# A change to a kernel

A Trainium2 kernel in raw Bass. Each change is traced through the code before it is run; then its result is given, and at the end why.

## The inputs

From the reference program:

~~~python
D_MODEL = 2048
BATCH = 1
SEQ = 256
DEPTH = 1
CHUNK = 64
HEAD_DIM = 128
N_HEADS_SB = 8
N_HEADS_CA = 8
W_SB = N_HEADS_SB * HEAD_DIM
W_CA = N_HEADS_CA * HEAD_DIM
LEFT_CHUNKS = 8
BAND = (LEFT_CHUNKS + 1) * CHUNK
REL_CLIP = 128
N_REL = REL_CLIP + CHUNK
Q_BLOCK = 128
D_FF = -(-8 * D_MODEL // (3 * 256)) * 256
D_PLE = 256
EPS = 1e-6
NEG = -1e30
IN_COLS = 3 * W_SB + 3 * W_CA + 2 * D_MODEL
DEPTH_2 = 2
N_MEM = 256
SC_WIDTH = 1024
SC_KERNEL = 3
SSD_HEADS = 32
SSD_HEAD_DIM = 64
SSD_WIDTH = SSD_HEADS * SSD_HEAD_DIM
SSD_STATE = 128
SSD_GROUPS = 4
SSD_CONV = 4
SSD_CHUNK = 128
SSD_CONV_DIM = SSD_WIDTH + 2 * SSD_GROUPS * SSD_STATE
DT_MIN = 0.001
DT_MAX = 0.1
MLA_HEADS = 16
MLA_Q_RANK = 768
MLA_KV_RANK = 512
MLA_NOPE = 128
MLA_ROPE = 64
MLA_V = 128
MLA_WIDTH = MLA_HEADS * MLA_V
ROPE_THETA = 10000.0
MEM_HEADS = 4
MEM_HEAD_DIM = 128
MEM_WIDTH = MEM_HEADS * MEM_HEAD_DIM
EVEN_IN = sum(EVEN_SPLITS)
EVEN_OUT = SC_WIDTH + SSD_WIDTH + MEM_WIDTH
def setup_inputs(seed=0):
    out = dict(first_inputs(seed))
    for name, value in second_inputs(seed + 1).items():
        if name != "x":
            out[name + "_2"] = value
    return out
def setup_inputs(seed=0):
    import zlib
    import numpy as np
    out = dict(_drawn_inputs(seed))
    spreads = {}
    factors = {'g_ple': 5.52,
     'mem_norm_w_2': 8.0,
     'ssd_conv_b_2': 6.653,
     'mem_k0_2': 3.869,
     'mem_v0_2': 3.078,
     'norm1_w_2': 6.241,
     'mla_q_norm_w_2': 8.0,
     'mla_kv_norm_w_2': 8.0,
     'mem_k1_2': 3.312}
    for name, (base, spread) in spreads.items():
        noise = np.random.default_rng([zlib.crc32(name.encode()), seed]).standard_normal(out[name].shape)
        drawn = base * np.exp(spread * noise) if base else spread * noise
        out[name] = __import__('jax').numpy.asarray(drawn.astype(out[name].dtype))
    for name, factor in factors.items():
        out[name] = (out[name] * factor).astype(out[name].dtype)
    return out
~~~

## The kernel

This version passes the check below. Parts that the changes do not touch are left out, as marked.

~~~python
from contextlib import ExitStack
import numpy as np
import concourse.bass as bass
from concourse import mybir
F32 = mybir.dt.float32
F32R = mybir.dt.float32r
I32 = mybir.dt.int32
ALU = mybir.AluOpType
ACT = mybir.ActivationFunctionType
AX = mybir.AxisListType
P = 128
TOK = 256
TH = TOK // P
D = 2048
NBW = 512
# ... lines 16 to 67 left out
    def times(self, n, plus=0):
        if isinstance(self.i, int):
            return n * (self.k + self.i * self.per) + plus
        return self.i * (n * self.per) + (n * self.k + plus)
# ... lines 72 to 82 left out
def program(nc, io, ctx):
    stream = io["stream"]
    base = (nc.sbuf_base + 63) // 64 * 64
    def place(name, shape, dt, at):
        return nc.alloc_sbuf_tensor_at(name, shape, dt, offset=base + at)
    def sem(name):
        return ctx.enter_context(nc.semaphore(name))
    def dram(name, shape):
        return nc.dram_tensor(name, shape, F32, kind="Internal").ap()
    K = 1024
# ... lines 93 to 95 left out
    AT, WD = 48 * K, 80 * K
    END = WD + 88 * K
# ... lines 98 to 101 left out
    x_t = pair("x_t", 16, AT)
# ... lines 103 to 106 left out
    ple_t = pair("ple_t", 2, END + 32 * K - 256)
    x3_t = pair("x3_t", 16, WD)
    tile = [place(f"tile{s}", [P, TH, NBW], F32, END + 4 * K * s) for s in range(2)]
    xin = [place(f"xin{s}", [P, TH, NBW], F32, END + 8 * K + 4 * K * s) for s in range(2)]
    junk = place("junk", [P, TH * NBW], F32, END + 16 * K)
    ident = place("ident", [P, P], F32, END + 20 * K)
    gain = place("gain", [P, P], F32, END + 20 * K + 512)
    past = place("past", [P, 3 * P], F32, END + 21 * K)
    stat = place("stat", [P, 64], F32, END + 23 * K)
    rstd = place("rstd", [P, 64], F32, END + 23 * K + 256)
    expo = place("expo", [P, 2], F32, END + 23 * K + 512)
    total = place("total", [P, 32], F32, END + 23 * K + 576)
    mean = place("mean", [P, 32], F32, END + 23 * K + 704)
    T0 = WD + 32 * K
    HEAD_AT = (T0, T0 + 3 * K, WD + 76 * K, WD + 79 * K)
    qk_b = [place(f"qk_b{s}", [P, TOK // SQ, 2 * SQ], F32, at) for s, at in enumerate(HEAD_AT)]
    v_h = [place(f"v_h{s}", [P, TH, HD], F32, at + 2 * K) for s, at in enumerate(HEAD_AT)]
    qk_t = [place(f"qk_t{s}", [P, 2 * TOK], F32, T0 + 6 * K + 2 * K * s) for s in range(2)]
    mem_c = place("mem_c", [P, 16, TOK], F32, T0)
    x_c = [place(f"x_c{n}", [P, 4, TOK], F32, T0 + (16 + 4 * n) * K if n < 3 else T0) for n in range(4)]
    H3 = 3 * P
    kinds = ("sb", "ca")
    z = {k: place(f"z_{k}", [P, H3], F32, T0 + 10 * K + 1536 * n) for n, k in enumerate(kinds)}
    prob = {k: place(f"prob_{k}", [P, H3], F32, T0 + 13 * K + 1536 * n) for n, k in enumerate(kinds)}
    keep = place("keep", [P, H3], F32, T0 + 16 * K)
    drop = place("drop", [P, H3], F32, T0 + 18 * K)
    left = place("left", [P, H3], F32, T0 + 20 * K)
    p_t = [place(f"p_t{s}", [P, H3], F32, T0 + 22 * K + 1536 * s) for s in range(2)]
    sm = place("sm", [P, 8], F32, T0 + 29 * K)
    e_rows = place("e_rows", [8, H3], F32, T0 + 30 * K)
    bias = place("bias", [P, 8, H3], F32, T0 + 32 * K)
    gates = [place(f"gates{s}", [P, 2, TH, NBW], F32, WD + 64 * K + 8 * K * s) for s in range(2)]
    h_b = place("h_b", [P, TOK // SQ, P], F32, END + 4 * K)
    h_t = place("h_t", [P, 4 * TOK], F32, END + 16 * K)
    r_b = place("r_b", [P, TOK // SQ, P], F32, END + 27 * K)
    r_t = place("r_t", [P, 4 * TOK], F32, END + 36 * K - 256)
    part = place("part", [P, 2, TH, NBW], F32, WD + 80 * K)
    g_half = place("g_half", [P, TH, NBW], F32, END + 8 * K)
    g_sig = place("g_sig", [P, TH, NBW], F32, END + 12 * K)
    pl_row = place("pl_row", [P, TH, TOK], F32, END + 30 * K - 256)
    pl_out = place("pl_out", [P, 4, TH, NBW], F32, WD + 40 * K)
    gf_row = place("gf_row", [P, D], F32, WD + 56 * K)
    pl_sig = place("pl_sig", [P, TH, NBW], F32, WD + 64 * K)
    x_raw = place("x_raw", [P, TH, NBW], F32, WD + 68 * K)
    z_t = pair("z_t", 28, WD + 32 * K)
    lat_t = pair("lat_t", 10, WD)
    o_t = pair("o_t", 20, WD + 20 * K)
    def row_of(at, *items):
        out = []
        for name, shape, dt in items:
            out.append(place(name, shape, dt, at))
            at += (int(np.prod(shape[1:])) * 4 + 31) // 32 * 32
        return out
    XT = END + 24 * K
    (col2, rowb, inv, posi, ones, tri, scal, posf, a_exp, dtz, dts, d_a, acum, e_ac, d_end, g_ss, g_ms, g_r,
     bm_t, cbm, zt, yb) = row_of(
        XT, ("col2", [P, 144], F32), ("rowb", [P, 96], F32), ("inv", [P, 32], F32), ("posi", [P, 2], I32),
# ... lines 164 to 181 stand in the diff
        mbuf.append(row_of(at, *[(f"m{n}_{name}", shape, F32) for name, shape in (
            ("qkv", [P, 4, TH, HD]), ("qk_t", [P, 2 * TOK]), ("prob", [P, 2 * TOK]), ("p_t", [P, 2 * TOK]),
            ("y", [P, TH, HD]), ("th", [P, TH, HD]), ("sm", [P, 8]))]))
    SETS = ((AT + 16 * K, AT + 20 * K, AT + 24 * K, AT + 28 * K), (END + 8 * K, XT + 7 * K, XT + 3 * K, END + 12 * K))
    set_b = [[place(f"set{n}_b{x}", [P, TOK // SQ, P], F32, at[x]) for x in range(2)] for n, at in enumerate(SETS)]
    set_t = [[place(f"set{n}_t{x}", [P, 4, TOK], F32, at[2 + x]) for x in range(2)] for n, at in enumerate(SETS)]
    mqkv = [[mbuf[0][0]], [mbuf[1][0], place("m1_qkv_b", [P, 4, TH, HD], F32, XT + 10 * K)]]
    sc_in, sc_cv, sc_y, sc_u, sc_w = row_of(
        AT, ("sc_in", [P, TOK // SQ, 4, P], F32), ("sc_cv", [P, 4, TOK], F32), ("sc_y", [P, 4 * TOK], F32),
        ("sc_u", [P, 4, TOK], F32), ("sc_w", [P, 4, TOK], F32))
    lat, = row_of(WD + 20 * K, ("lat", [P, TH, 1344], F32))
    ybuf, = row_of(WD, ("ybuf", [P, TH, D], F32))
    (kr, cosn, sinn, ang, ang2, ang3, lz0, lz1, lp0, lp1, lpt0, lpt1) = row_of(
        WD + 73 * K, ("kr", [P, TH, 64], F32), ("cosn", [P, TH, 64], F32), ("sinn", [P, TH, 64], F32),
        ("ang", [P, TH, 64], F32), ("ang2", [P, TH, 64], F32), ("ang3", [P, TH, 64], F32),
        ("lz0", [P, H3], F32), ("lz1", [P, H3], F32), ("lp0", [P, H3], F32), ("lp1", [P, H3], F32),
        ("lpt0", [P, H3], F32), ("lpt1", [P, H3], F32))
    lz, lp, lpt = (lz0, lz1), (lp0, lp1), (lpt0, lpt1)
    kr_pad = place("kr_pad", [P, TH, 192], F32, WD + 76 * K)
    kr_t = place("kr_t", [P, 2, TOK], F32, END + 16 * K)
    lqk, q_b, lrope0 = row_of(
        XT + 3 * K, ("lqk", [P, 2, 2, TOK], F32), ("q_b", [P, TOK // SQ, 2 * SQ], F32), ("lrope0", [P, TH, P], F32))
    k_b = place("k_b", [P, TOK // SQ, 2 * SQ], F32, WD + 86 * K)
    lv = [place(f"lv{n}", [P, TH, HD], F32, XT + at * K) for n, at in enumerate((14, 10, 11))]
    lrope = (lrope0, place("lrope1", [P, TH, P], F32, WD + 74 * K + 512))
    lr0, lr1, lsm, rswap = row_of(
        WD + 60 * K, ("lr0", [P, TOK], F32), ("lr1", [P, TOK], F32),
        ("lsm", [P, 16], F32), ("rswap", [P, TH, P], F32))
    lr = (lr0, lr1)
    causal = place("causal", [P, H3], F32, END + 21 * K)
    lat_junk = place("lat_junk", [P, 2560], F32, XT + 3 * K)
    o_b = place("o_b", [P, TOK // SQ, P], F32, END + 8 * K)
    o_r = place("o_r", [P, 4 * TOK], F32, END + 12 * K)
    zgt = place("zgt", [P, TH, NBW], F32, WD + 64 * K)
    res, fin = row_of(WD + 60 * K, ("res", [P, 4, TH, NBW], F32), ("fin", [P, D], F32))
    acc = [ctx.enter_context(nc.psum_tensor(f"acc{n}", [P, NBW], F32)) for n in range(4)]
    turn = [ctx.enter_context(nc.psum_tensor(f"turn{n}", [P, NBW], F32)) for n in range(2)]
    ps_s = ctx.enter_context(nc.psum_tensor("ps_s", [P, NBW], F32))
    ps_y = ctx.enter_context(nc.psum_tensor("ps_y", [P, NBW], F32))
    d_mem = dram("d_mem", (TOK, 4 * NBW))
    d_in = dram("d_in", (TOK, W_IN1))
    d_x = [dram(f"d_x{n}", (TOK, D)) for n in range(3)]
    d_h = dram("d_h", (TOK, NBW))
    d_e = dram("d_e", (8, 4 * P))
    d_skew = dram("d_skew", (P, 8, 4 * P))
    d_ev = dram("d_ev", (TOK, 10240))
    d_ac = dram("d_ac", (TH, 32 * P))
# ... lines 229 to 242 left out
    H_MOVES = 16 + 4 * 16
    MEM_C = ((0, 1), (1, 2), (2, 4), (4, 6), (6, 8))
    mem_in = [sem(f"mem_in{n}") for n in range(3)]
    cols_in = sem("cols_in")
    act_moved = sem("act_moved")
    blocks_in, heads_in = sem("blocks_in"), sem("heads_in")
    OUT_MOVES, RES_MOVES = 16 + 4 * 16, 4 * 16
    BLOCKS = {"out": 0, "mix": 0, "ffo": 4, "gate": 8, "eout": 12}
    turned = sem("turned")
    turn_hi = sem("turn_hi")
    turn_lo = sem("turn_lo")
    squared = sem("squared")
    sum_ready = sem("sum_ready")
    mean_ready = sem("mean_ready")
    rstd_ready = sem("rstd_ready")
    zeroed = sem("zeroed")
    const_ready = sem("const_ready")
    mask_ready = sem("mask_ready")
    pe_once = sem("pe_once")
    act_once = sem("act_once")
    ones_ready = sem("ones_ready")
    e_built = sem("e_built")
    bias_in, bias_ready = sem("bias_in"), sem("bias_ready")
    at_loaded = [sem(f"at_loaded{s}") for s in range(4)]
    AT_LOADS = 4 * 80
    at_qk = sem("at_qk")
    at_scores, at_z = sem("at_scores"), sem("at_z")
    at_abs, at_exp0, at_keep = sem("at_abs"), sem("at_exp0"), sem("at_keep")
    at_drop, at_scan, at_left = sem("at_drop"), sem("at_scan"), sem("at_left")
    at_max, at_exp, at_inv = sem("at_max"), sem("at_exp"), sem("at_inv")
    at_prob = {k: sem(f"at_prob_{k}") for k in ("sb", "ca")}
    at_pt_ps, at_pt = sem("at_pt_ps"), sem("at_pt")
    at_y_ps, at_y_hi, at_y_lo = sem("at_y_ps"), sem("at_y_hi"), sem("at_y_lo")
    gates_in = [sem(f"gates_in{s}") for s in range(2)]
    gates_sig = sem("gates_sig")
    ff_mul = sem("ff_mul")
    ple_lo = sem("ple_lo")
    late_in = sem("late_in")
    pl_mul, pl_sum = sem("pl_mul"), sem("pl_sum")
    small_in = sem("small_in")
    cc = sem("cc")
    dt_v, dt_out = sem("dt_v"), sem("dt_out")
    m_loaded = [sem(f"m_loaded{s}") for s in range(2)]
    sets_in = sem("sets_in")
    m_qk, m_scores, m_max, m_max2, m_exp, m_inv, m_pt_ps, m_pt = (
        sem(f"m_{n}") for n in ("qk", "scores", "max", "max2", "exp", "inv", "pt_ps", "pt"))
    m_y_ps, m_zs, m_y, m_yt_ps, m_hi, m_lo = (
# ... lines 290 to 296 stand in the diff
    s_gm, s_gr, s_tile = (sem(f"s_{n}") for n in ("gm", "gr", "tile"))
    c_in, c_u, c_th, c_zs, c_w, c_ut, c_wt, c_conv, c_y, c_hi, c_lo = (
        sem(f"c_{n}") for n in ("in", "u", "th", "zs", "w", "ut", "wt", "conv", "y", "hi", "lo"))
    lat_ms, lat_r, lat_ps, lat_hi, lat_lo = (sem(f"lat_{n}") for n in ("ms", "r", "ps", "hi", "lo"))
    r_step, r_kr = sem("r_step"), sem("r_kr")
    l_rot, l_qr_ps, l_qk, l_qr, l_scores, l_z, l_max, l_exp, l_inv, l_pt_ps, l_pt, l_y_ps, l_y = (
        sem(f"l_{n}") for n in ("rot", "qr_ps", "qk", "qr", "scores", "z", "max", "exp", "inv",
                                "pt_ps", "pt", "y_ps", "y"))
    l_rp = sem("l_rp")
    l_zs, l_tile = sem("l_zs"), sem("l_tile")
    fin_mul = sem("fin_mul")
    fin_ready, fin_act, fin_out = sem("fin_ready"), sem("fin_act"), sem("fin_out")
    TURN = {"mem": 0, "x": 4, "mix": 8, "ffn": 12, "ffo": 16, "ple": 27, "x3": 31,
            "sy": 35, "x4": 39, "oy": 43}
    STORED = {"mem": 0, "win": 2, "mix": 12, "ffo": 14, "gate": 16, "l2": 18,
              "sc": 24, "eout": 28, "omem": 30, "uq": 31, "ukv": 34, "oout": 38}
    LOADED = {"mem": 0, "x": 2, "mix": 4, "ffo": 6, "gate": 8, "eout": 10, "oout": 12}
    def blk(stage, b, i=0, nb=2):
        return At(B0[stage] + b, i, nb)
    def natural(a):
        return a.rearrange("p (c b i) -> p c b i", c=4, i=SQ)
    def regrouped(a, on=True):
        return a.rearrange("p (b c i) -> p c b i", b=4, i=SQ) if on else natural(a)
    def res_tile(stage, units, b, k, step):
        n, at = divmod(b * units + k - RES_AT[stage][step], units)
        return n - 1 if at == 0 and 1 <= n <= (3 if stage == "ffo" else 4) else None
    def moved_blocks(stage, b):
        return OUT_MOVES * 3 + RES_MOVES * (BLOCKS[stage] + b + 1)
    def written(b):
        return b.times(1, 3)
    block = ctx.enter_context(nc.Block())
    @block.sync
    def _(sp):
        def load(u):
            sp.wait_ge(lo_ready, u.times(1, 1))
            sp.dma_start(raw[:, u.slot, :], stream[bass.ds(u.times(1), 1), :, :].rearrange("a p n -> p (a n)"))\
              .then_inc(raw_landed[u.slot], 16)
        def load_mem_c(n):
            w = slice(2 * MEM_C[n][0], 2 * MEM_C[n][1])
            if n >= 3:
                sp.wait_ge(mem_in[n % 3], 16)
            sp.dma_start(mem_c[:, w, :], io["mem_cols"][:, w, :]).then_inc(mem_in[n % 3], 16)
        load_mem_c(0)
        for u in range(RING):
            load(At(u))
            load_mem_c(u + 1)
        with sp.Fori(0, N_UNITS // RING - 1) as i:
# ... lines 344 to 355 left out
    def _(pool):
        def load_tile(src, b, slot, value):
            for s_, v_ in value:
                pool.wait_ge(s_, v_)
            pool.dma_start(xin[slot][:, :, :], src[:, :, bass.ds(b.times(NBW), NBW)])\
                .then_inc(xin_landed[slot], 16)
        def store_tile(dst, b, slot, s_, v_):
            pool.wait_ge(s_, v_)
# ... lines 364 to 481 left out
        def residual(stage, old, new, ready, turns):
            for b in range(2):
                load_tile(halves(old), At(b), b, [])
            for b in range(4):
                s_, v_ = ready(b)
                store_tile(halves(new), At(b), b % 2, s_, v_)
# ... lines 488 to 571 left out
        def sc_pair(i, last):
            g = At(1 + i)
            if not last:
                pool.wait_ge(s_silu, g.times(1))
                load_u(g)
            store_block(ev_v, "sc", 2 * i, 0, At(12 + 2 * i), 0)
            if not last:
                pool.wait_ge(s_y, g.times(1))
# ... lines 580 to 582 left out
            if last:
                pool.wait_ge(s_y, 4)
# ... lines 585 to 587 left out
            pool.tensor_tensor(g_r[:, :], g_ms[:, :], expo[:, :], ALU.pow).then_inc(s_gr, 1)
# ... lines 589 to 684 left out
    def _(pe):
        def unit(u, src, chunk, bank, first, last, width=NBW):
# ... lines 687 to 745 left out
        for _ in range(AHEAD):
            nc.tensor.matmul(ps_s[:, 0:TOK], ones[:, 0:P], ones[:, :], start=True, stop=True)
# ... lines 748 to 759 left out
        def attend(p, i):
            for j in range(4):
                J, m, s, kind = At(j, i, 4), At(j // 2, i, 2), j % 2, ("sb", "ca")[j % 2]
                if p == HEAD_AT_UNIT[j] + 1:
# ... lines 764 to 766 left out
                    nc.tensor.matmul(ps_s[:, 0:P], q[:, 0:P], k[:, 0:P], start=True, stop=True)
                    nc.tensor.matmul(ps_s[:, P:H3], q[:, P:TOK], k, start=True, stop=True)\
# ... lines 769 to 776 left out
                if p == HEAD_AT_UNIT[j] + 6:
# ... lines 778 to 780 left out
                    nc.tensor.matmul(ps_y[:, 0:TOK], v_h[j][:, 0, :], p_t[s][:, 0:TOK],
                                     start=True, stop=False)
                    nc.tensor.matmul(ps_y[:, P:TOK], v_h[j][:, 1, :], p_t[s][:, TOK:H3],
# ... lines 784 to 797 left out
        for c in range(2):
            for t in range(TH):
                mm = nc.tensor.transpose(ps_s[:, (2 * c + t) * P:(2 * c + t + 1) * P],
# ... lines 801 to 813 left out
        before = residual("mix", m_t, 8, TURN["mix"], TURN["ffn"], (sums_out, B0["mix"] + 3 + 3),
                          lambda: turn_tile(At(TURN["mix"] + 3), tile[0], tile_ready, 6))
# ... lines 816 to 832 left out
        before = residual("ffo", ff_t, 22, TURN["ffo"], TURN["ple"], (sums_out, B0["ffo"] + 3 + 3), None)
# ... lines 834 to 837 left out
        before = residual("gate", x_t, 8, TURN["ple"], TURN["x3"], (tile_ready, 4 + 3 + 3), before)
        def mem_job(n, J, p):
            _, _, pr_, pt_, y_, th_, sm_ = mbuf[n]
            qkv_ = mqkv[n][J.k % len(mqkv[n])]
            if p == 1:
# ... lines 843 to 846 left out
                for t in range(TH):
                    mm = nc.tensor.matmul(ps_s[:, t * TOK:(t + 1) * TOK], set_t[n][0][:, j % 4, t * P:(t + 1) * P],
# ... lines 849 to 857 left out
            if p == 5:
# ... lines 859 to 864 left out
                for t in range(TH):
                    for k in range(2):
                        mm = nc.tensor.matmul(ps_y[:, t * P:(t + 1) * P], pt_[:, (2 * k + t) * P:(2 * k + t + 1) * P],
                                              qkv_[:, 2, k, :], start=k == 0, stop=k == 1)
                mm.then_inc(m_y_ps, 1)
            if p == 7:
                pe.wait_ge(m_y, J.times(1, 1))
                for t in range(TH):
                    mm = nc.tensor.transpose(ps_y[:, TOK + t * P:TOK + (t + 1) * P], y_[:, t, :], ident[:, :])
# ... lines 874 to 881 left out
                    if turns is not None:
                        source(turns, k)
                    if beside:
                        beside(units * b + k)
                    unit(At(U0[stage] + units * (b0 + b) + k, i, 2 * units), src, chunk + UCH * k, n.k % 2,
                         k == 0, k == units - 1)
        opening_pair("ein", x3_t, TURN["x3"])
        for i in range(4):
            pair_of("ein", 2, i, 1, 8, x3_t, 0, lambda p: mem_job(0, At(0, i, 1), p - 6))
        u = At(U0["dt"])
        pe.wait_ge(lo_ready, u.times(1, 1 + RING))
        pe.wait_ge(m_lo, 5)
        for c in range(16):
            w = slice(64 * c, 64 * c + 64)
            for x in range(2):
                mm = nc.tensor.matmul(ps_y[0:64, 0:TOK], w_hi[:, u.slot, w], x3_t[x][:, c, :],
                                      start=c == 0 and x == 0, stop=c == 15 and x == 1)
        mm.then_inc(unit_used, 1)
        def time_steps(p):
            if p == 1:
                pe.wait_ge(dt_v, 1)
                for t in range(TH):
                    for part in range(2):
                        mm = nc.tensor.matmul(ps_y[:, TOK + 32 * t:TOK + 32 * t + 32], dt_t[:, t * P:(t + 1) * P],
                                              ident[0:64, 32 * part:32 * part + 32], start=part == 0, stop=part == 1)
                mm.then_inc(pe_once, 1)
            if p == 5:
                pe.wait_ge(dt_v, 4)
                pe.wait_ge(mask_ready, 2)
                nc.tensor.matmul(ps_y[:, 64:128], tri[:, :], d_a[:, :], start=True, stop=True)
                nc.tensor.matmul(ps_y[:, 128:192], ones[:, 0:P], d_a[:, :], start=True, stop=True)\
                    .then_inc(pe_once, 1)
            if p == 7:
                pe.wait_ge(dt_v, 5)
                nc.tensor.transpose(ps_s[0:64, 0:P], acum[:, :], ident[:, :]).then_inc(pe_once, 1)
        pair_of("ez", 0, 0, 0, 8, x3_t, 0, time_steps)
        def ssd(p, g):
            n = At(g)
            if p == 7:
                pe.wait_ge(dt_v, 7)
                pe.wait_ge(s_yb, n.times(1, 1))
                pe.wait_ge(s_silu, n.times(1, 1))
                turn_rows([cv[:, c, t * P:(t + 1) * P] for t in range(TH) for c in range(4)]).then_inc(s_xt, 1)
                nc.tensor.transpose(ps_s[:, 0:P], cv[:, 4, 0:P], ident[:, :])
                for t in range(TH):
                    w = slice(t * P, (t + 1) * P)
                    mm = nc.tensor.matmul(ps_s[:, (1 + t) * P:(2 + t) * P], cv[:, 4, w], cv[:, 5, w],
# ... lines 929 to 936 stand in the diff
                pe.wait_ge(s_state, n.times(1, 1))
                for t in range(TH):
                    for h in range(HG):
                        w = slice(h * SP_, (h + 1) * SP_)
                        for half in range(2):
                            r = slice(half * SP_, (half + 1) * SP_)
# ... lines 943 to 949 stand in the diff
                    pe.wait_ge(s_tile, n + 1)
                    pe.wait_ge(turn_lo, 2 * (TURN["sy"] + n) + h + 2)
                    for c in range(2):
                        for t in range(TH):
                            at = (2 * h + c) * P
                            mm = nc.tensor.transpose(ps_y[:, (c * TH + t) * P:(c * TH + t + 1) * P],
                                                     yb[:, t, at:at + P], ident[:, :])
                    mm.then_inc(turned, 1)
        def sc_beside(p, g):
            ssd(p, g)
            if g:
                turn_group(p, g - 1)
        for g in range(4):
            pair_of("sc", 2 * g, 0, 0, 8, x3_t, 0, lambda p: sc_beside(p, g))
        for q, (b, k) in enumerate(EOUT_ORDER):
            if k == 0:
                pe.wait_ge(sums_out, B0["eout"] + b + 1)
            turn_group(q, 3)
            if q == 6:
                pe.wait_ge(turn_lo, 2 * TURN["x4"] + 2)
                pe.wait_ge(m_lo, 5)
            if q in (20, 24):
                pe.wait_ge(c_lo, q // 4 - 4)
            unit(At(U0["eout"] + q), z_t, UCH * k, (B0["eout"] + b) % 2, k == 0, k == 13)
        for b in range(2, 4):
            pe.wait_ge(sums_out, B0["eout"] + b + 1)
            for k in range(14):
                unit(At(U0["eout"] + 14 * b + k), z_t, UCH * k, (B0["eout"] + b) % 2, k == 0, k == 13)
        opening_pair("olow", x_t, TURN["x4"], OLW)
        pe.wait_ge(sums_out, B0["olow"] + 3)
        for k in range(8):
            unit(At(U0["olow"] + 16 + k), x_t, UCH * k, 0, k == 0, k == 7, OLW)
        def latents(h):
            if h == 0:
                pe.wait_ge(sums_out, B0["olow"] + 2 + 3)
            pe.wait_ge(lat_lo, h + 1)
            for c in range(2):
                for t in range(TH):
                    at = (2 * h + c) * P
                    mm = nc.tensor.transpose(turn[h % 2][:, (c * TH + t) * P:(c * TH + t + 1) * P],
                                             lat[:, t, at:at + P], ident[:, :])
            mm.then_inc(lat_ps, 1)
        def omem_beside(p):
            if p in (2, 4, 6, 8, 10):
                latents(p // 2 - 1)
            if p == 14:
                pe.wait_ge(r_kr, 1)
                for a in range(2):
                    at = 64 * (1 - a)
                    for t in range(TH):
                        mm = nc.tensor.transpose(ps_s[:, (a * TH + t) * P:(a * TH + t + 1) * P],
# ... lines 1001 to 1021 left out
        def latent_heads(p):
            if p == 0:
                mem_job(1, At(7), 7)
            for J in range(16):
# ... lines 1026 to 1033 left out
                if q == 1:
# ... lines 1035 to 1038 left out
                    for out, qw, kw in ((ps_s[:, 0:P], slice(0, P), slice(0, P)),
                                        (ps_s[:, P:H3], slice(P, TOK), slice(0, TOK))):
# ... lines 1041 to 1050 left out
                if q == 4:
# ... lines 1052 to 1055 left out
                    nc.tensor.matmul(ps_y[:, 0:P], lpt[s][:, 0:P], v[:, 0, :], start=True, stop=True)
                    nc.tensor.matmul(ps_y[:, P:TOK], lpt[s][:, P:TOK], v[:, 0, :],
                                     start=True, stop=False)
                    nc.tensor.matmul(ps_y[:, P:TOK], lpt[s][:, TOK:H3], v[:, 1, :],
# ... lines 1060 to 1089 left out
    def _(act):
# ... lines 1091 to 1195 left out
        def attend(p, i):
            for j in range(4):
# ... lines 1198 to 1209 left out
                if p == HEAD_AT_UNIT[j] + 6:
                    act.wait_ge(at_y_ps, J.times(1, 3))
                    head = At(j // 2 + 8 * s, i, 2)
                    nc.scalar.activation(y_t[0][:, bass.ds(head.times(1), 1), :].rearrange("p c t -> p (c t)"),
                                         ps_y[:, 0:TOK], ACT.Copy).then_inc(at_y_hi, 1)
# ... lines 1215 to 1233 left out
        nc.scalar.activation(ple_t[0][:, :, :].rearrange("p c t -> p (c t)"), ps_s[:, :], ACT.Copy)\
            .then_inc(act_once, 1)
        def residual(stage, units, turns, dst, g, col, count, ready, before, gate=None):
# ... lines 1237 to 1272 left out
        before = residual("mix", 8, TURN["ffn"], x_t, 32, 16, 8, from_sums("mix"),
                          at_turn(lambda: high(At(TURN["mix"] + 3), m_t, At(3))))
# ... lines 1275 to 1296 left out
        before = residual("ffo", 22, TURN["ple"], x_t, 48, 24, 12, from_sums("ffo"),
                          lambda k: high_ffn(10, 0) if k == 8 else None)
# ... lines 1299 to 1314 left out
        before = residual("gate", 8, TURN["x3"], x3_t, 64, 40, 16, lambda b: (tile_ready, 4 + b + 3),
                          before, ple_gate)
# ... lines 1317 to 1323 left out
        def mem_job(n, J, p, dst, chunk):
            _, qk_, pr_, pt_, y_, th_, sm_ = mbuf[n]
            qkv_ = mqkv[n][J.k % len(mqkv[n])]
            if p == 2:
# ... lines 1328 to 1333 left out
                for t in range(TH):
                    last = nc.scalar.activation(pr_[:, t * TOK:(t + 1) * TOK], ps_s[:, t * TOK:(t + 1) * TOK],
# ... lines 1336 to 1338 left out
            if p == 7:
                act.wait_ge(m_yt_ps, J.times(1, 1))
                nc.scalar.activation(dst[0][:, bass.ds(chunk, 1), :].rearrange("p c t -> p (c t)"),
                                     ps_y[:, TOK:2 * TOK], ACT.Copy, scale=0.5).then_inc(m_hi, 1)
# ... lines 1343 to 1388 left out
        def ssd(p, g):
            n, i, last_group = At(g), g, g == 3
            if p == 0:
                act.wait_ge(s_ut, n.times(1, 1))
                for c in range(6):
                    ch = At(c + 4 * g) if c < 4 else At(12 + 4 * (c - 3) + g)
                    last = nc.scalar.activation(cv[:, c, :], u_t[:, c, :], ACT.Identity,
# ... lines 1396 to 1402 left out
            if p == 4:
                act.wait_ge(s_conv, n.times(3, 3))
                c_ = cv[:, :, :].rearrange("p c t -> p (c t)")
                nc.scalar.activation(c_, c_, ACT.Silu, scale=2.0).then_inc(s_silu, 1)
                act.wait_ge(s_z, n.times(16, 16))
                nc.scalar.activation(zt[:, :, :], zt[:, :, :], ACT.Silu).then_inc(s_zs, 1)
            if p == 7:
                act.wait_ge(s_xt, n.times(1, 1))
                for h in range(2):
                    last = nc.scalar.activation(rows_of(xs[:, :, :].rearrange("p t n -> p (t n)"), h), turn[h][:, :],
                                                ACT.Copy)
                last.then_inc(s_xs, 1)
            if p == 10:
                act.wait_ge(s_st, n.times(1, 1))
                nc.scalar.activation(st[:, :], ps_s[:, :], ACT.Copy).then_inc(s_state, 1)
# ... lines 1418 to 1425 left out
        def high_group(p, n):
            for h in range(2):
                if p == (4 if n < 3 else 1) + 3 * h + 1:
                    act.wait_ge(turned, 2 * (TURN["sy"] + n) + h + 1)
                    for c in range(2):
                        ch = 4 * n + 2 * h + c
                        last = nc.scalar.activation(z_t[0][:, ch, :], ps_y[:, c * TOK:(c + 1) * TOK], ACT.Copy,
# ... lines 1433 to 1504 left out
        def omem_beside(p):
# ... lines 1506 to 1512 left out
            if p == 14:
                act.wait_ge(pe_once, 7 - 2)
                nc.scalar.activation(kr_t[:, :, :].rearrange("p a t -> p (a t)"), ps_s[:, :], ACT.Copy).then_inc(act_once, 1)
# ... lines 1516 to 1607 left out
    def _(dve):
        def split(u):
            dve.wait_ge(hi_ready, u.times(1, 1))
            s = u.slot
            nc.vector.tensor_tensor(w_lo[:, s, :], raw[:, s, :], w_hi[:, s, :].bitcast(F32),
                                    ALU.subtract).then_inc(lo_ready, 1)
        def split_beside(u):
            dve.wait_ge(hi_ready, u.times(1, 1))
            hi, src = (x[:, u.slot, :].rearrange("p (c h n) -> p c h n", h=2, n=32)[:, :, 1, :] for x in (w_hi, raw))
            nc.vector.tensor_tensor(hi, src, hi.bitcast(F32), ALU.subtract).then_inc(lo_ready, 1)
# ... lines 1618 to 1624 left out
        def low(n, dst, b, g=None):
            for h in range(2):
                dve.wait_ge(turn_hi, n.times(2, h + 1))
                if g is None:
                    w = bass.ds(b.times(4, 2 * h), 2)
                    last = nc.vector.tensor_tensor(
                        dst[1][:, w, :].rearrange("p c t -> p (c t)"), turn[h][:, :],
                        dst[0][:, w, :].rearrange("p c t -> p (c t)").bitcast(F32), ALU.subtract)
                else:
                    for c in range(2):
                        w = bass.ds(b.times(4, 2 * h + c), 1)
                        last = nc.vector.scalar_tensor_tensor(
# ... lines 1637 to 1640 left out
                            op0=ALU.mult, op1=ALU.subtract)
# ... lines 1642 to 1647 left out
        def low_blocks(n, src, dst, b, g=None):
            dve.wait_ge(turn_hi, 2 * (n + 1))
            if g is None:
                w = slice(4 * b, 4 * b + 4)
                last = nc.vector.tensor_tensor(dst[1][:, w, :].rearrange("p c t -> p (c t)"), src[:, :],
                                               dst[0][:, w, :].rearrange("p c t -> p (c t)").bitcast(F32),
                                               ALU.subtract)
            else:
                for c in range(4):
                    last = nc.vector.scalar_tensor_tensor(
                        out=dst[1][:, 4 * b + c, :], in0=src[:, c * TOK:(c + 1) * TOK],
                        scalar=gain[:, g + 4 * b + c:g + 4 * b + c + 1],
                        in1=dst[0][:, 4 * b + c, :].bitcast(F32), op0=ALU.mult, op1=ALU.subtract)
# ... lines 1661 to 1687 left out
        def low_cols(dst, src, chunk, g, n):
            dve.wait_ge(turn_hi, n + 1)
            for c in range(2):
                last = nc.vector.scalar_tensor_tensor(
                    out=dst[1][:, chunk + c, :], in0=src[:, c, :], scalar=gain[:, g + chunk + c:g + chunk + c + 1],
                    in1=dst[0][:, chunk + c, :].bitcast(F32), op0=ALU.mult, op1=ALU.subtract)
# ... lines 1694 to 1722 left out
        def attend(p, i):
            for j in range(4):
# ... lines 1725 to 1731 left out
                if p == HEAD_AT_UNIT[j] + 1:
# ... lines 1733 to 1737 left out
                    nc.vector.scalar_tensor_tensor(out=z[kind][:, :], in0=ps_s[:, 0:H3], scalar=SCALE,
# ... lines 1739 to 1745 left out
                if p == HEAD_AT_UNIT[j] + 2 and kind == "sb":
# ... lines 1747 to 1757 left out
                    nc.vector.tensor_tensor(left[:, :], z["sb"][:, :], left[:, :], ALU.subtract)\
# ... lines 1759 to 1770 left out
                if p == HEAD_AT_UNIT[j] + 6:
                    dve.wait_ge(at_y_hi, J.times(1, 1))
                    w = bass.ds(At(j // 2 + 8 * s, i, 2).times(1), 1)
                    nc.vector.tensor_tensor(
                        y_t[1][:, w, :].rearrange("p c t -> p (c t)"), ps_y[:, 0:TOK],
                        y_t[0][:, w, :].rearrange("p c t -> p (c t)").bitcast(F32),
                        ALU.subtract).then_inc(at_y_lo, 1)
# ... lines 1778 to 1806 left out
        nc.vector.tensor_tensor(ple_t[1][:, :, :].rearrange("p c t -> p (c t)"), ps_s[:, :],
                                ple_t[0][:, :, :].rearrange("p c t -> p (c t)").bitcast(F32),
                                ALU.subtract).then_inc(ple_lo, 1)
        def residual(stage, units, turns, dst, g, add, before, norm_of=None):
# ... lines 1811 to 1846 left out
        before = residual("mix", 8, TURN["ffn"], x_t, 32, add_to("mix", 8),
                          at_turn(lambda: low(At(TURN["mix"] + 3), m_t, At(3))))
# ... lines 1849 to 1868 left out
        def next_ffn(p, n, i):
# ... lines 1870 to 1873 left out
            if p == 9:
                dve.wait_ge(turn_hi, At(TURN["ffo"] + n, i, 1).times(2, 2))
                w = bass.ds(At(n, i, 1).times(4), 4)
                nc.vector.tensor_tensor(ff_t[1][:, w, :].rearrange("p c t -> p (c t)"), h_t[:, :],
                                        ff_t[0][:, w, :].rearrange("p c t -> p (c t)").bitcast(F32),
                                        ALU.subtract).then_inc(turn_lo, 2)
# ... lines 1880 to 1883 left out
        before = residual("ffo", 22, TURN["ple"], x_t, 48, add_to("ffo", 22), lambda k: next_ffn(k, 10, 0))
# ... lines 1885 to 1906 left out
        before = residual("gate", 8, TURN["x3"], x3_t, 64, ple_add, before, (3, 24, 16))
        def mem_job(n, J, p, dst, chunk):
            _, qk_, pr_, pt_, y_, th_, sm_ = mbuf[n]
            qkv_ = mqkv[n][J.k % len(mqkv[n])]
            if p == 1:
                dve.wait_ge(m_scores, J.times(1, 1))
                nc.vector.tensor_reduce(sm_[:, 0:2], ps_s[:, :].rearrange("p (t n) -> p t n", t=TH), AX.X,
# ... lines 1914 to 1925 left out
            if p == 5:
# ... lines 1927 to 1929 left out
                for t in range(TH):
                    last = nc.vector.scalar_tensor_tensor(out=y_[:, t, :], in0=ps_y[:, t * P:(t + 1) * P],
# ... lines 1932 to 1934 left out
            if p == 7:
                dve.wait_ge(m_hi, J.times(1, 1))
                nc.vector.scalar_tensor_tensor(
                    out=dst[1][:, bass.ds(chunk, 1), :].rearrange("p c t -> p (c t)"),
                    in0=ps_y[:, TOK:2 * TOK], scalar=0.5,
                    in1=dst[0][:, bass.ds(chunk, 1), :].rearrange("p c t -> p (c t)").bitcast(F32),
                    op0=ALU.mult, op1=ALU.subtract).then_inc(m_lo, 1)
# ... lines 1942 to 1980 left out
        def time_steps(p):
            if p == 0:
                summed(At(U0["dt"]))
                nc.vector.tensor_copy(dt_t[:, :], ps_y[0:64, 0:TOK]).then_inc(dt_v, 1)
            if p == 2:
                dve.wait_ge(pe_once, 2)
                dve.wait_ge(cc, 3)
                for t in range(TH):
                    w = slice(32 * t, 32 * t + 32)
                    last = nc.vector.scalar_tensor_tensor(out=dtz[:, w], in0=ps_y[:, TOK + 32 * t:TOK + 32 * t + 32],
                                                          scalar=scal[:, t:t + 1],
                                                          in1=rowb[:, 0:32], op0=ALU.mult, op1=ALU.add)
                last.then_inc(dt_v, 1)
            if p == 4:
                dve.wait_ge(act_once, 7)
                nc.vector.scalar_tensor_tensor(out=dts[:, :], in0=dtz[:, :], scalar=0.0, in1=dts[:, :],
                                               op0=ALU.max, op1=ALU.add).then_inc(dt_v, 1)
                dve.wait_ge(dt_v, 3)
                for t in range(TH):
                    w = slice(32 * t, 32 * t + 32)
                    last = nc.vector.scalar_tensor_tensor(out=d_a[:, w], in0=dts[:, w], scalar=-1.0,
                                                          in1=a_exp[:, :], op0=ALU.mult, op1=ALU.mult)
                last.then_inc(dt_v, 1)
            if p == 5:
                dve.wait_ge(pe_once, 3)
                nc.vector.tensor_copy(acum[:, :], ps_y[:, 64:128]).then_inc(dt_v, 1)
                dve.wait_ge(dt_v, 5)
                nc.vector.tensor_tensor(d_end[:, :], ps_y[:, 128:160], acum[:, 0:32], ALU.subtract)\
                    .then_inc(dt_v, 1)
            if p == 7:
                dve.wait_ge(pe_once, 4)
                nc.vector.tensor_copy(ac_t[:, :], ps_s[0:64, 0:P]).then_inc(dt_v, 1)
                dve.wait_ge(act_once, 9)
        def turn_u(g):
            dve.wait_ge(s_u, 64 * (g + 1))
            dve.wait_ge(s_conv, 3 * g)
            nc.vector.transpose(u_t[:, :, :].rearrange("p c (a i) -> p c a i", i=SQ),
                                u_b[:, :, :].rearrange("p a (c i) -> p c a i", i=SQ)).then_inc(s_ut, 1)
        def ez_beside(p):
            time_steps(p)
            if p == 10:
                turn_u(0)
        splits("ez", 16, 0, 0, 0, ez_beside)
        dve.wait_ge(mask_ready, 2)
        def per_head(a, width):
            return a.unsqueeze(2).to_broadcast([P, HG, width])
        def ssd(p, g):
            n = At(g)
            if p in (0, 1, 2):
                back = p + 1
                if p == 0:
                    dve.wait_ge(s_tap, n.times(1, 1))
                else:
                    dve.wait_ge(s_conv, n.times(3, p))
                for c in range(6):
                    u = u_t[:, c, 0:TOK - back]
                    ch = At(c + 4 * g) if c < 4 else At(12 + 4 * (c - 3) + g)
                    w = col2[:, bass.ds(ch.times(1, 24 + 24 * (3 - back)), 1)]
# ... lines 2039 to 2051 stand in the diff
                    a = dts[:, bass.ds(32 * t + HG * g, HG)]
                    last = nc.vector.tensor_tensor(xdt[:, t, :].rearrange("p (h d) -> p h d", h=HG),
                                                   xs[:, t, :].rearrange("p (h d) -> p h d", h=HG),
                                                   per_head(a, SP_), ALU.mult)
                last.then_inc(s_xdt, 1)
                dve.wait_ge(s_xdt, n.times(1, 1))
                nc.vector.tensor_tensor(xde[:, :].rearrange("p (h d) -> p h d", h=HG),
# ... lines 2059 to 2064 stand in the diff
                    d_ = dec[:, t, :].rearrange("p (h q) -> p h q", h=HG)
                    last = nc.vector.tensor_tensor(d_, d_, cbm[:, t, :].unsqueeze(1).to_broadcast([P, HG, P]),
                                                   ALU.mult)
                last.then_inc(s_m, 1)
            if p == 10:
                for t in range(TH):
                    x_ = xs[:, t, :].rearrange("p (h d) -> p h d", h=HG)
# ... lines 2072 to 2077 stand in the diff
                for t in range(TH):
                    nc.vector.tensor_tensor(yb[:, t, :], turn[t][:, :], xs[:, t, :], ALU.add)
                nc.vector.tensor_tensor(xdt[:, 1, :].rearrange("p (h d) -> p h d", h=HG),
                                        ps_y[:, :].rearrange("p (h d) -> p h d", h=HG),
                                        per_head(e_ac[:, bass.ds(n.times(HG), HG)], SP_), ALU.mult)\
                    .then_inc(s_ya, 1)
                dve.wait_ge(s_ya, n.times(1, 1))
                nc.vector.tensor_tensor(yb[:, 1, :], yb[:, 1, :], xdt[:, 1, :], ALU.add).then_inc(s_yb, 1)
            if p == 13:
                dve.wait_ge(s_zs, n.times(1, 1))
                dve.wait_ge(s_yb, n.times(1, 2))
                nc.vector.tensor_tensor(yb[:, :, :], yb[:, :, :], zt[:, :, :], ALU.mult).then_inc(s_yg, 1)
            if p == 14:
                dve.wait_ge(s_sq, n.times(1, 1))
                nc.vector.tensor_scalar(g_ms[:, :], g_ss[:, :], 1.0 / NBW, EPS, ALU.mult, ALU.add)\
                    .then_inc(s_gm, 1)
            if p == 15:
                dve.wait_ge(s_gr, n.times(1, 1))
                for t in range(TH):
                    last = nc.vector.tensor_scalar(yb[:, t, :], yb[:, t, :], g_r[:, t:t + 1], None, ALU.mult)
                last.then_inc(s_tile, 1)
        def low_group(p, n):
            for h in range(2):
                if p == (4 if n < 3 else 1) + 3 * h + 1:
                    dve.wait_ge(turn_hi, 2 * (TURN["sy"] + n) + h + 1)
                    for c in range(2):
                        ch = 4 * n + 2 * h + c
                        last = nc.vector.scalar_tensor_tensor(
                            out=z_t[1][:, ch, :], in0=ps_y[:, c * TOK:(c + 1) * TOK], scalar=gain[:, 96 + ch:97 + ch],
                            in1=z_t[0][:, ch, :].bitcast(F32), op0=ALU.mult, op1=ALU.subtract)
                    last.then_inc(turn_lo, 1)
        def sc_beside(p, g):
            ssd(p, g)
            if g:
                low_group(p, g - 1)
            if p == 11 and g < 3:
                turn_u(g + 1)
        for g in range(4):
            splits("sc", 16, 16 * g, 0, 0, lambda k: sc_beside(k, g))
        def blocks_of(dst, part):
            return nc.vector.transpose(dst[:, :, :].rearrange("p c (a i) -> p c a i", i=SQ),
                                       sc_in[:, :, part, :].rearrange("p a (c i) -> p c a i", i=SQ))
        def short(k, j):
            if k == 9 * j + 4:
                dve.wait_ge(c_in, 64 * (j + 1))
                nc.vector.tensor_tensor(sc_in[:, :, 1, :], sc_in[:, :, 1, :], sc_in[:, :, 2, :], ALU.mult)\
                    .then_inc(c_u, 1)
# ... lines 2125 to 2156 left out
            if k == 9 * j + 13:
                dve.wait_ge(c_hi, j + 1)
                w = slice(20 + 4 * j, 24 + 4 * j)
                nc.vector.tensor_tensor(z_t[1][:, w, :].rearrange("p c t -> p (c t)"), sc_y[:, :],
                                        z_t[0][:, w, :].rearrange("p c t -> p (c t)").bitcast(F32),
                                        ALU.subtract).then_inc(c_lo, 1)
# ... lines 2163 to 2190 left out
        def tables(k):
# ... lines 2192 to 2206 left out
            if k == 1:
# ... lines 2208 to 2211 left out
                nc.vector.tensor_scalar(ang2[:, :, :], ang2[:, :, :], ROUND, None, ALU.subtract)\
# ... lines 2213 to 2250 left out
        def omem_beside(p):
            if p in (2, 4, 6, 8, 10):
                h = p // 2 - 1
                dve.wait_ge(lat_hi, h + 1)
                for c in range(2):
                    last = nc.vector.scalar_tensor_tensor(
                        out=lat_t[1][:, 2 * h + c, :], in0=turn[h % 2][:, c * TOK:(c + 1) * TOK],
                        scalar=gain[:, 112 + 2 * h + c:113 + 2 * h + c],
                        in1=lat_t[0][:, 2 * h + c, :].bitcast(F32), op0=ALU.mult, op1=ALU.subtract)
# ... lines 2260 to 2296 left out
        def latent_heads(p):
            if p == 0:
                mem_job(1, At(7), 7, o_t, 19)
            for J in range(16):
                s, q = J % 2, p - 2 * J
                sums = lsm[:, 8 * s:8 * s + 8]
                if q == 1:
                    dve.wait_ge(l_scores, J + 1)
                    nc.vector.scalar_tensor_tensor(out=lz[s][:, :], in0=ps_s[:, 0:H3], scalar=L_SCALE,
# ... lines 2306 to 2316 left out
                if q == 4:
                    dve.wait_ge(l_y_ps, J + 3)
                    dve.wait_ge(l_inv, J + 1)
                    for t in range(TH):
                        y_ = ybuf[:, t, J // 4 * NBW:(J // 4 + 1) * NBW].rearrange("p (b c i) -> p b c i", b=4, i=SQ)
                        y_ = y_[:, :, J % 4, :] if J < 12 else ybuf[:, t, J * P:(J + 1) * P]
                        z_ = ps_y[:, t * P:(t + 1) * P]
# ... lines 2324 to 2329 left out
            for n in range(4):
# ... lines 2331 to 2340 left out
                for h in range(2):
                    if n == 3 and p == GATED + 8 * n + 2 * h:
                        dve.wait_ge(turn_hi, 2 * (TURN["oy"] + n) + h + 1)
                        w = slice(4 * n + 2 * h, 4 * n + 2 * h + 2)
                        nc.vector.tensor_tensor(o_t[1][:, w, :].rearrange("p c t -> p (c t)"), turn[0][:, :],
                                                o_t[0][:, w, :].rearrange("p c t -> p (c t)").bitcast(F32),
                                                ALU.subtract).then_inc(turn_lo, 1)
# ... lines 2348 to 2462 left out
~~~

## The check

Each version is built for the chip and then run in the instruction-level simulator with its race detector on. The run must end, and the outputs must be finite and agree with the reference within bounds. A version can fail by a data race, a semaphore race, a deadlock, NaN or inf, wrong values, a read of memory that it has not written, or a refusal by the build. The simulator fills memory that was never written with NaN and refuses most reads of bytes that still belong to an earlier tile.

## Change 1, to the kernel above

~~~diff
--- before.py
+++ after.py
@@ -164,18 +164,23 @@
         ("ones", [P, TOK], F32), ("tri", [P, P], F32), ("scal", [P, 2], F32), ("posf", [P, 2], F32), ("a_exp", [P, 32], F32),
         ("dtz", [P, 64], F32), ("dts", [P, 64], F32), ("d_a", [P, 64], F32), ("acum", [P, 64], F32),
         ("e_ac", [P, 32], F32), ("d_end", [P, 32], F32), ("g_ss", [P, 2], F32), ("g_ms", [P, 2], F32),
-        ("g_r", [P, 2], F32), ("bm_t", [P, P], F32), ("cbm", [P, TH, P], F32),
+        ("g_r", [P, 2], F32), ("bm_t", [P, P], F32R), ("cbm", [P, TH, P], F32),
         ("zt", [P, TH, NBW], F32), ("yb", [P, TH, NBW], F32))
     dt_t = place("dt_t", [64, TOK], F32, XT + 10 * K)
     HG = 8
     SP_ = 64
     dec, u_in, cv, xs, xdt, xde, st = row_of(
         AT, ("dec", [P, TH, HG * P], F32), ("u_in", [P, TH, 768], F32), ("cv", [P, 6, TOK], F32),
-        ("xs", [P, TH, NBW], F32), ("xdt", [P, TH, NBW], F32), ("xde", [P, NBW], F32), ("st", [P, NBW], F32))
+        ("xs", [P, TH, NBW], F32), ("xdt", [P, TH, NBW], F32), ("xde", [P, NBW], F32), ("st", [P, NBW], F32R))
     u_b = place("u_b", [P, TOK // SQ, 6 * SQ], F32, AT + 8 * K)
     u_t = place("u_t", [P, 6, TOK], F32, END + 8 * K)
     th = place("th", [P, 6 * TOK], F32, AT + 8 * K)
     zth = place("zth", [P, TH, NBW], F32, END + 16 * K)
+    xde_lo = place("xde_lo", [P, NBW], F32R, AT + 28 * K)
+    xde_hi = place("xde_hi", [P, NBW], F32R, END + 14 * K)
+    st_lo = place("st_lo", [P, NBW], F32R, END + 16 * K)
+    bm_lo, cq_hi, cq_lo = row_of(END + 21 * K, ("bm_lo", [P, P], F32R), ("cq_hi", [P, P], F32R),
+                                 ("cq_lo", [P, P], F32R))
     ac_t = place("ac_t", [64, P], F32, AT + 30 * K)
     mbuf = []
     for n, at in enumerate((AT, WD + 60 * K)):
@@ -290,7 +295,7 @@
         sem(f"m_{n}") for n in ("y_ps", "zs", "y", "yt_ps", "hi", "lo"))
     s_tap = sem("s_tap")
     s_u, s_ac, s_z = sem("s_u"), sem("s_ac"), sem("s_z")
-    s_ut, s_conv, s_th, s_silu, s_xt, s_cb = (sem(f"s_{n}") for n in ("ut", "conv", "th", "silu", "xt", "cb"))
+    s_ut, s_conv, s_parts, s_silu, s_xt, s_cb = (sem(f"s_{n}") for n in ("ut", "conv", "parts", "silu", "xt", "cb"))
     s_xs, s_cbm, s_xdt, s_xde, s_min = (sem(f"s_{n}") for n in ("xs", "cbm", "xdt", "xde", "min"))
     s_dec, s_st, s_state, s_m, s_xd, s_y = (sem(f"s_{n}") for n in ("dec", "st", "state", "m", "xd", "y"))
     s_ya, s_yb, s_zth, s_zs, s_yg, s_sq = (sem(f"s_{n}") for n in ("ya", "yb", "zth", "zs", "yg", "sq"))
@@ -929,8 +934,10 @@
                                           start=True, stop=True)
                 mm.then_inc(s_cb, 1)
             if p == 10:
-                pe.wait_ge(s_xde, n.times(1, 1))
-                nc.tensor.matmul(ps_s[:, :], bm_t[:, :], xde[:, :], start=True, stop=True).then_inc(s_st, 1)
+                pe.wait_ge(s_parts, n.times(5, 4))
+                nc.tensor.matmul(ps_s[:, :], bm_t[:, :], xde_hi[:, :], start=True, stop=False)
+                nc.tensor.matmul(ps_s[:, :], bm_t[:, :], xde_lo[:, :], start=False, stop=False)
+                nc.tensor.matmul(ps_s[:, :], bm_lo[:, :], xde_hi[:, :], start=False, stop=True).then_inc(s_st, 1)
             if p == 12:
                 pe.wait_ge(s_m, n.times(1, 1))
                 pe.wait_ge(s_xd, n.times(1, 1))
@@ -943,7 +950,10 @@
                             nc.tensor.matmul(turn[t][r, w], dec[:, t, h * P + half * SP_:h * P + (half + 1) * SP_],
                                              xdt[:, t, w], start=True, stop=True, tile_position=(0, half * SP_))
                 pe.wait_ge(turn_lo, 2 * (TURN["sy"] + g) + 2)
-                nc.tensor.matmul(ps_y[:, :], cv[:, 5, P:TOK], st[:, :], start=True, stop=True).then_inc(s_y, 1)
+                pe.wait_ge(s_parts, n.times(5, 5))
+                nc.tensor.matmul(ps_y[:, :], cq_hi[:, :], st[:, :], start=True, stop=False)
+                nc.tensor.matmul(ps_y[:, :], cq_lo[:, :], st[:, :], start=False, stop=False)
+                nc.tensor.matmul(ps_y[:, :], cq_hi[:, :], st_lo[:, :], start=False, stop=True).then_inc(s_y, 1)
         def turn_group(p, n):
             for h in range(2):
                 if p == (4 if n < 3 else 1) + 3 * h:
@@ -2039,13 +2049,20 @@
                     last = nc.vector.scalar_tensor_tensor(out=cv[:, c, back:], in0=u, scalar=w,
                                                           in1=cv[:, c, back:], op0=ALU.mult, op1=ALU.add)
                 last.then_inc(s_conv, 1)
+            if p == 6:
+                dve.wait_ge(s_silu, n.times(1, 1))
+                nc.vector.tensor_copy(cq_hi[:, :], cv[:, 5, P:TOK]).then_inc(s_parts, 1)
+                dve.wait_ge(s_parts, n.times(5, 1))
+                nc.vector.tensor_tensor(cq_lo[:, :], cv[:, 5, P:TOK], cq_hi[:, :].bitcast(F32), ALU.subtract)
             if p == 7:
                 dve.wait_ge(s_cb, n.times(1, 1))
-                nc.vector.tensor_copy(bm_t[:, :], ps_s[:, 0:P])
+                nc.vector.tensor_copy(bm_t[:, :], ps_s[:, 0:P]).then_inc(s_parts, 1)
                 for t in range(TH):
                     last = nc.vector.tensor_tensor(cbm[:, t, :], ps_s[:, (1 + t) * P:(2 + t) * P], tri[:, :],
                                                    ALU.mult)
-                last.then_inc(s_cbm, 1)
+                dve.wait_ge(s_parts, n.times(5, 2))
+                nc.vector.tensor_tensor(bm_lo[:, :], ps_s[:, 0:P], bm_t[:, :].bitcast(F32), ALU.subtract)\
+                    .then_inc(s_cbm, 1)
             if p == 8:
                 dve.wait_ge(s_xs, n.times(1, 1))
                 for t in range(TH):
@@ -2059,6 +2076,11 @@
                                         xdt[:, 0, :].rearrange("p (h d) -> p h d", h=HG),
                                         per_head(d_end[:, bass.ds(n.times(HG), HG)], SP_), ALU.mult)\
                     .then_inc(s_xde, 1)
+                dve.wait_ge(s_xde, n.times(1, 1))
+                nc.vector.tensor_copy(xde_hi[:, :], xde[:, :]).then_inc(s_parts, 1)
+                dve.wait_ge(s_parts, n.times(5, 3))
+                nc.vector.tensor_tensor(xde_lo[:, :], xde[:, :], xde_hi[:, :].bitcast(F32), ALU.subtract)\
+                    .then_inc(s_parts, 1)
             if p == 9:
                 dve.wait_ge(s_dec, n.times(1, 1))
                 for t in range(TH):
@@ -2072,6 +2094,10 @@
                     last = nc.vector.tensor_tensor(x_, x_, per_head(rowb[:, bass.ds(n.times(HG, 64), HG)], SP_),
                                                    ALU.mult)
                 last.then_inc(s_xd, 1)
+            if p == 11:
+                dve.wait_ge(s_state, n.times(1, 1))
+                nc.vector.tensor_tensor(st_lo[:, :], ps_s[:, :], st[:, :].bitcast(F32), ALU.subtract)\
+                    .then_inc(s_parts, 1)
             if p == 12:
                 dve.wait_ge(s_y, n.times(1, 1))
                 dve.wait_ge(s_xd, n.times(1, 1))
~~~

### Trace

1. Hunks in diff order.
 - Placement: `bm_t` and `st` become F32R. New F32R buffers are `xde_lo` (AT+28K, 2K), `xde_hi` (END+14K, 2K), `st_lo` (END+16K, 2K) and `bm_lo`, `cq_hi`, `cq_lo` (END+21K, 512 bytes each).
 - Semaphores: `s_th` becomes `s_parts`.
 - PE p 10: one matmul into `ps_s` becomes three, and the wait on `s_xde` becomes `s_parts` 5g+4.
 - PE p 12: one matmul into `ps_y` becomes three, with a new wait on `s_parts` 5g+5.
 - DVE p 6: `cq_hi`, `cq_lo`. DVE p 7: `bm_t` gains an increment, `bm_lo` is added and takes over the `s_cbm` increment.
 - DVE p 8: `xde_hi`, `xde_lo`. DVE p 11: `st_lo` from `ps_s` and `st`.

2. Addresses at AT. `dec` 0-8K, `u_in` 8-14K, `cv` 14-20K, `xs` 20-24K, `xdt` 24-28K, `xde` 28-30K, `st` 30-32K. So `xde_lo` lies exactly on `xde`. Does writing one destroy the other too soon? `xde_hi` copies `xde` and increments `s_parts` to 5g+3. The subtraction waits for that, then reads `xde` element by element and writes the same elements. `xde` has no printed reader afterwards, because PE now takes `xde_hi` and `xde_lo`. The overlap is an exact in-place one with two tensor inputs, not a shifted one. For two-input ops the Trainium skill's VectorE page rules out the split-half modes, so no half runs ahead.

3. Addresses at END. `u_t` covers END+8K to 14K, `xde_hi` 14K to 16K, `st_lo` 16K to 18K. `ident` is at 20K and `gain` at 20K+512 to 21K. The three small ones fill 21K to 22.5K, below `stat` at 23K. `turn_u(g+1)` at p 11 writes `u_t` only, which ends where `xde_hi` starts. Other names over these bytes are `xin[1]`, `junk`, `zth`, `past`, `causal`, `kr_t` and set 1.

4. Can the next residual's DMA into `xin[1]` (END+12K to 16K) hit `xde_hi` in group 3? `residual` begins with two loads with no wait list. The Pool's last `sc_pair` has `pool.wait_ge(s_y, 4)`, and `s_y` reaches 4 on a PE matmul after the last read of `xde_hi`. Loads issued by Pool after that are ordered. The `eout` call itself is left out; that it follows the sc pairs is the natural placement. Set 1 also occupies XT+3K, where `zt` and `yb` live, so it cannot be live during these groups anyway.

5. Does the `junk` or `zth` area at END+16K clash with `st_lo`? The square lines of ACT are left out, but they feed `s_sq` and must follow `s_yg`. DVE makes `s_yg` at p 13, after waiting `s_y` at p 12, and `s_y` comes after the matmul that reads `st_lo`. The next `st_lo` write, p 11 of the next group, follows DVE's wait on `s_sq` at p 14. Any square output there falls between uses.

6. Is `causal` already live at END+21K when `cq_hi` is written? Its writer is left out. It shares bytes with `past`, and is read only by the latent heads. The printed `mask_ready` waits around sc reach 2, for `tri`. Nothing printed shows it built before sc, so this stays unsettled rather than a finding. `past` belongs to the first layer's attention, long finished.

7. Count `s_parts`. Group 0: `cq_hi` 1, `bm_t` 2, `xde_hi` 3, `xde_lo` 4, `st_lo` 5. Group 1 goes 6 to 10, and group 3 goes 16 to 20. DVE waits 5g+1, 5g+2, 5g+3 match the producer just issued. PE waits 4 and 5, then 9 and 10, then 14 and 15, then 19 and 20. All increments come from DVE, which the Trainium skill's TensorE page calls strict FIFO, so no wait can be met by a different one. `cq_lo` has no increment, but it is earlier on the same queue than increment 5g+2, and PE waits for 5g+5.

8. Read-after-write on DVE. The VectorE page warns that consecutive ops need a semaphore even on one engine. `cq_lo` waits 5g+1, `bm_lo` waits 5g+2, `xde_hi` waits `s_xde`, and `xde_lo` waits 5g+3. `st_lo` waits `s_state`, which ACT raises on writing `st`. Each dependent read has its wait.

9. PSUM banks. At p 7 DVE reads `ps_s` three ways after `s_cb`; PE next writes it at p 10 behind 5g+4, after `bm_lo`. ACT reads it after `s_st`, and DVE at p 11 after `s_state`, so ACT and DVE do not read it together. PE's next write to it, p 7 of group g+1, waits `s_yb` at g+2, raised by DVE after its p 12 work, hence after `st_lo`; in group 1 that means 2. `ps_y` keeps its `turn_lo` wait. Each three-matmul group has start on the first only and covers one whole bank, so accumulation is clean.

10. Could the new DVE waits deadlock? At p 6 DVE waits `s_silu`, which ACT gives at its p 4 after `s_conv` 3g+3, produced by DVE at p 2. At p 11 DVE waits `s_state`: PE p 10 needs 5g+4 from DVE p 8, then ACT p 10 copies. DVE already waits `s_cb` at p 7 and `s_y` at p 12 for PE's same-numbered steps, so a wait on an earlier PE step asks for no further weight slots. The chain runs forward.

11. Write-after-read. `cq_hi`, `cq_lo`, `st_lo`, `xde_hi` and `bm_lo` are overwritten in group g+1 after DVE waited `s_y` of group g. `cv` chunk 5 is read by DVE at p 6; ACT rewrites it after `s_ut`, raised by DVE at p 11. `ac_t` under `st` is as before, since ACT still writes `st` at p 10.

12. Types and values. `bm_t` and `st` have only the changed readers, through `.bitcast(F32)` or F32R matmuls whose operands are all F32R. `st_lo` and `bm_lo` each take a single PSUM input, as the PSUM page requires. High times high plus two cross terms loses only low times low. No printed line uses `s_th`.

13. Weighing: no fault follows from printed lines. The riskiest new access is `xde_hi` at END+14K, closed by `pool.wait_ge(s_y, 4)`; the residue is the unseen time at which `causal` is built. The forecast is a pass.

Verdict before the run: it passes the check (chance of passing: 82 in 100).

### Result

The version passed the check.

## Why change 1 passed

A near version read memory that it had not written, or went out of bounds:

~~~text
RuntimeError: Attempt to read data for sbuf tensor ident_71 (id: 28) accessed memory that's potentially conflicting with
  - st_lo_162 (line 87, 
~~~

From that version to this one:

~~~diff
--- before.py
+++ after.py
@@ -179,6 +179,7 @@
     xde_lo = place("xde_lo", [P, NBW], F32R, AT + 28 * K)
     xde_hi = place("xde_hi", [P, NBW], F32R, END + 14 * K)
-    st_lo, bm_lo, cq_hi, cq_lo = row_of(END + 20 * K, ("st_lo", [P, NBW], F32R), ("bm_lo", [P, P], F32R),
-                                      ("cq_hi", [P, P], F32R), ("cq_lo", [P, P], F32R))
+    st_lo = place("st_lo", [P, NBW], F32R, END + 16 * K)
+    bm_lo, cq_hi, cq_lo = row_of(END + 21 * K, ("bm_lo", [P, P], F32R), ("cq_hi", [P, P], F32R),
+                                 ("cq_lo", [P, P], F32R))
     ac_t = place("ac_t", [64, P], F32, AT + 30 * K)
     mbuf = []
~~~

The easiest place to break was where the small new buffers sit beside tables that stay live. `ident` covers END+20K to 20K+512 and `gain` runs from there to 21K. Both are still read during the groups: `turn_group` transposes `yb` with `ident[:, :]`, and `low_group` scales by `gain[:, 96 + ch:97 + ch]`.

This version keeps clear of them with `st_lo = place("st_lo", [P, NBW], F32R, END + 16 * K)`, which fills 16K to 18K. `row_of(END + 21 * K, ...)` puts `bm_lo`, `cq_hi` and `cq_lo` in 21K to 22.5K, exactly the 1536 bytes of `past` and short of `stat` at 23K.

The near version began that row at END+20K with `st_lo`, so its 2K covered `ident`, `gain` and 1K of `past`. DVE wrote it at p 11 of group 0, and the message names `ident_71` read against `st_lo_162`. The reader is likely the group 1 transpose of `yb`; the message does not name it. By recount the same row also laid `cq_lo` over `stat` and `rstd`.

The deciding rule comes from the message: the simulator refuses most reads, under the old name, of bytes that a later write took for another tensor. A simulator pass settles nothing about the chip.

The trace in hindsight. The forecast was right. Step 3 decided it: "`ident` is at 20K and `gain` at 20K+512 to 21K", with the new buffers placed around them.

Step 4 is false in "Set 1 also occupies XT+3K, where `zt` and `yb` live". XT+3072 falls in `dtz`; `zt` starts at XT+5760 and `yb` at XT+9856. Of these two, the piece at XT+3K reaches only `zt`; the piece at XT+7K reaches both.

Step 3's list of "Other names over these bytes" is incomplete: `h_t`, `g_sig` and `o_r` lie there too.

Step 4 guessed the place of the `eout` call, step 5 rested on left-out square lines, and step 6 on the unseen writer of `causal`. The pass settles all three for the simulator.

To carry over. When new buffers are placed at hand-written offsets over old ones, add up each one's bytes and compare them with every constant table, such as `ident` or `gain`, that is still read after the first write.
